# A change to a kernel

A Trainium2 kernel in raw Bass. Each change is traced through the code before it is run; then its result is given, and at the end why.

## The inputs

From the reference program:

~~~python
D_MODEL = 1024
BATCH = 1
SEQ = 1024
DEPTH = 1
DEC_BATCH = 8
DEC_SEQ = 1
PAST_LEN = 4096
PAGE_SIZE = 128
D_MIX = D_MODEL
NSA_WIDTH = D_MIX // 2
SSM_WIDTH = D_MIX - NSA_WIDTH
HEAD_DIM = 64
N_HEADS = NSA_WIDTH // HEAD_DIM
N_KV = 2
GQA = N_HEADS // N_KV
KV_WIDTH = N_KV * HEAD_DIM
N_BRANCH = 3
CMP_BLOCK = 32
SEL_BLOCK = 64
CMP_PER_SEL = SEL_BLOCK // CMP_BLOCK
N_SEL = 16
WINDOW = 512
WIN_QBLOCK = 128
SEL_QCHUNK = 32
SSM_GROUP = 16
N_SSM_GROUPS = SSM_WIDTH // SSM_GROUP
SSM_STATE = 64
N_BUCKETS = 32
MAX_DISTANCE = 128
N_MEM = 256
MEM_HEADS = 4
MEM_HEAD_DIM = 128
MEM_WIDTH = MEM_HEADS * MEM_HEAD_DIM
D_FF = -(-(8 * D_MODEL) // (3 * 256)) * 256
EPS = 1e-6
NEG = -1e30
TINY = 1e-30
FORCE = 1e4
SCALE = HEAD_DIM ** -0.5
MEM_SCALE = MEM_HEAD_DIM ** -0.5
OFF_KVC = NSA_WIDTH
OFF_KVS = OFF_KVC + 2 * KV_WIDTH
OFF_KVW = OFF_KVS + 2 * KV_WIDTH
OFF_GATE = OFF_KVW + 2 * KV_WIDTH
OFF_U = OFF_GATE + N_HEADS * N_BRANCH
IN_COLS = OFF_U + SSM_WIDTH
~~~

The reference program's inputs, by name, type and shape:

~~~text
x_prompt: float32 [1, 1024, 1024]
x_sample: float32 [8, 1, 1024]
cache_kv_cmp: float32 [1, 320, 128, 2, 2, 64]
cache_kv_sel: float32 [1, 320, 128, 2, 2, 64]
cache_kv_win: float32 [1, 8, 512, 2, 2, 64]
state_ssm_re: float32 [1, 8, 32, 64]
state_ssm_im: float32 [1, 8, 32, 64]
cache_mem_kv: float32 [1, 8, 256, 2, 4, 128]
page_table: int32 [8, 32]
mem_prompt: float32 [1, 256, 1024]
w_in: float32 [1, 1024, 1816]
w_out: float32 [1, 1024, 1024]
norm_g: float32 [1, 6, 1024]
grp_norm_g: float32 [1, 1024]
cmp_pos: float32 [1, 2, 32, 64]
cmp_proj: float32 [1, 2, 64, 64]
rel_bias: float32 [32, 8]
ssm_a_re: float32 [1, 32, 64]
ssm_a_im: float32 [1, 32, 64]
ssm_b_re: float32 [1, 32, 64, 16]
ssm_b_im: float32 [1, 32, 64, 16]
ssm_c_re: float32 [1, 32, 16, 64]
ssm_c_im: float32 [1, 32, 16, 64]
ssm_d: float32 [1, 512]
ssm_log_dt: float32 [1, 32]
glu_w: float32 [1, 512, 512]
glu_b: float32 [1, 512]
mem_norm_g: float32 [1, 1024]
xq: float32 [1, 1024, 512]
xkv: float32 [1, 1024, 1024]
xo: float32 [1, 512, 1024]
ffn_wi: float32 [1, 1024, 5632]
ffn_wo: float32 [1, 2816, 1024]
~~~

## The kernel

This version passes the check below. Parts that the changes do not touch are left out, as marked.

~~~python
from contextlib import ExitStack
from math import log, pi
import numpy as np
import concourse.bass as bass
from concourse import mybir
F32 = mybir.dt.float32
F32R = mybir.dt.float32r
I32 = mybir.dt.int32
U32 = mybir.dt.uint32
ALU = mybir.AluOpType
ACT = mybir.ActivationFunctionType
X = mybir.AxisListType.X
# ... lines 13 to 15 left out
T = 1024
NT = T // P
DB = 8
TC = T + DB
CH = TC // 3
HD = 64
NH = 8
# ... lines 23 to 41 left out
NPAIR = 16
L4 = 4
NC = T // L4
# ... lines 45 to 57 left out
QS = 4
AHEAD = 2
NPM = AHEAD + 1
VL = T + P - 1
def bucket_ranges():
    n = np.arange(T)
    big = 16 + (np.log(np.maximum(n, 16).astype(np.float32) / 16) / log(8) * 16).astype(np.int32)
    b = np.where(n < 16, n, np.minimum(big, 31))
    return [(int(v), int(np.argmax(b == v)), int(T - 1 - np.argmax(b[::-1] == v))) for v in np.unique(b)]
def token_tile(i):
    return (i * P, P) if i < NT else (T, DB)
def attention_units():
    out = []
    for i in range(NT):
        out.append((i, 0, 0, 0, 4 * (i + 1)))
        for h in range(NH):
            out.append((i, h, 1, 0, P * (i + 1)))
            k0 = max(0, i - 4) * P
            out.append((i, h, 2, k0, P * (i + 1) - k0))
    return out
SUMS_AT = 2
LINE_AT = {SUMS_AT + 3 * n: n for n in range(4 * DB)}
BETWEEN = {a + 1: [("sT", n)] for a, n in LINE_AT.items()}
BETWEEN.update({SUMS_AT + 3 * 4 * DB + 1 + 2 * b: [("sP", b)] for b in range(DB)})
BETWEEN.update({122: ["sc"], 124: ["sps", "scT"], 127: ["sov", "ix1"], 130: ["ix2"]})
def ffn_items():
    items = []
    for grp in range(NGRP):
        for k in group_tiles(grp):
            items += [("g", k), ("u", k)]
        items += [("o", grp, m) for m in range(0, 8, 2)]
    return items
def group_tiles(grp):
    return range(grp * FG, min(NF, (grp + 1) * FG))
TAIL = [("glu", 0), ("gT", 0), ("gT", 1), ("gT", 2)] + [("n0", i) for i in range(4)]
TAIL += [("glu", 1), ("gT", 3)] + [("n0", i) for i in range(4, NT)]
TAIL += [("wT", b) for b in range(DB)] + [("gT", 4), "wS", ("gT", 5), ("glu", 2), "wP", ("gT", 6), "wO", ("gT", 7), ("glu", 3)]
TAIL += [("gT", n) for n in range(8, 2 * DB)]
KV_AT = {4: 1, 8: 2, 13: 3, 18: 5, 22: 6, 26: 7}
# ... lines 97 to 102 stand in the diff
    order = []
    for i in range(NT + 1 + LAG):
        if i <= NT:
            order.append((f"b{n}", i))
        if i == 1:
            order.append(("rs", n))
        if i >= LAG:
            order.append((f"f{n}", i - LAG))
    return order
def psum_plan():
    order = ["par"] + [("n1", i) for i in range(NT + 1)] + ["C", "h0"]
    order += [("in", m, c) for m in range(4, 6) for c in range(2)]
    order += [("mn", i) for i in range(2)]
    order += [("in", m, c) for m in range(6, 8) for c in range(2)]
    order += [("mk", c) for c in range(8)]
    order += [("SA", 0)]
    for j in range(NPAIR):
        order += ([("SA", j + 1)] if j + 1 < NPAIR else []) + [("SB", j)]
    for i in range(NT + 1):
        order += [("kv", i)] + ([("kT", i - 1)] if i else [])
    order += ["cproj"]
    order += [("in", m, c) for m in range(4) for c in range(2)]
    for j in range(NPAIR):
        order += [("V", j)] + ([("bt", j - 8)] if j >= 8 else [])
    order += ["ys", "st"] + [("sst", q) for q in range(4)]
    n = len(attention_units())
    for a in range(n + AHEAD + 1):
        if a < n:
            order.append(("SC", a))
        if AHEAD <= a < n + AHEAD:
            order.append(("TR", a - AHEAD))
        if a > AHEAD:
            order.append(("PV", a - AHEAD - 1))
        order += BETWEEN.get(a, [])
    for key in TAIL:
        order += [key + (0,), key + (1,)] if key[0] == "glu" else [key]
    order += ["gS"] + [("ss", c) for c in range(2)] + ["gP", "gO", "oT0", "oT1"]
    order += [("n0", NT)]
    order += [("wo", m, c) for m in range(8) for c in range(2)]
# ... lines 142 to 158 left out
def hymba_step(nc, x_prompt, x_sample, cache_kv_cmp, cache_kv_sel, cache_kv_win, state_ssm_re, state_ssm_im,
# ... lines 160 to 167 left out
    with ctx:
        def sb(name, shape, dt=F32):
            return ctx.enter_context(nc.sbuf_tensor(name, shape, dt))
        def sem(name):
            return ctx.enter_context(nc.semaphore(name))
        ident = sb("ident", [P, P])
# ... lines 174 to 204 left out
        A = sb("A", [P, 49504])
        def at(first, *shape):
            n = int(np.prod(shape))
            v = A[:, first:first + n]
            if len(shape) == 2:
                v = v.rearrange("p (a b) -> p a b", b=shape[1])
            elif len(shape) == 3:
                v = v.rearrange("p (a b c) -> p a b c", b=shape[1], c=shape[2])
            elif len(shape) == 4:
                v = v.rearrange("p (a b c d) -> p a b c d", b=shape[1], c=shape[2], d=shape[3])
            return v
        def exact(name, first, *shape, dt=F32R):
            v = nc.alloc_sbuf_tensor_at(name, [P, int(np.prod(shape))], dt, offset=arena_at + 4 * first)[:, :]
            if len(shape) == 2:
                v = v.rearrange("p (a b) -> p a b", b=shape[1])
            return v
        qT = at(26720, 4, TC)
        vkeep = at(8224, NT, 2 * P)
        kTd = exact("kTd", 14368, 2 * NKV, T, dt=F32)
        kH = exact("kH", 33056, 2 * NKV, T)
        kL = exact("kL", 14368, 2 * NKV, T)
        qS = exact("qS", 43296, QS, P)
        U2 = at(10272, NPAIR, NC)
        summ = at(0, DB, 2 * P)
        kcTs = at(2048, DB, P)
        vcs = at(3072, DB, P)
        hT = at(18464, KD, TC)
        wkv = at(26720, KD, KVC + NG)
        gring = [at(30848, ROWS * 256), at(4128, ROWS * 256), at(6176, ROWS * 256)]
        NS = 4
        wring = at(33056, NS, KD, P)
        xin = at(0, NT + 1, D)
        junk = at(10272, D)
        uTm = at(29792, 2, TC)
        kvst = at(47488, 2, KVC + NG)
        posP = at(43872, 256)
        cprod = at(44128, 2, 256)
        prow = at(44896, P)
        drow = at(45024, P)
        dtrow = at(49376, P)
        kvS = kvst[:, NT % 2, 0:KVC]
        H = at(0, NC + 1, 2, NPAIR)
        CP = at(37152, 2, NPAIR, 5, 32)
# ... lines 248 to 253 stand in the diff
        cc = at(26720 + 1024, 2, NPAIR, 16)
        q = at(26720 + 1536, 4, NPAIR, 16)
        craw = at(26720 + 2560, 8, HD)
        h0row = at(14368, 2, 2048)
        V8 = at(46000, VL)
        prm = at(47200, 16, NPAIR)
        st_rows = at(49280, P)
        sst_rows = at(0, 4 * D)
        r1 = at(44896, 16, 2, 2 * NPAIR)
        turn = A[:, 46400:46400 + 17 * 64].rearrange("p (n a b j) -> p n a b j", n=17, a=2, b=2)
        apw = at(44896 + 1024, 15, 2, NPAIR)
        us3 = at(42656, NPAIR, DB)
        h0T = at(42784, 2, NPAIR, DB)
        hs = at(43040, 2, NPAIR, DB)
        yF = at(44896, 4, TC)
        SQ = at(44896, 4, TC)
        RS = at(41280, TC)
        oF = at(0, 4, TC)
        junkR = at(26720, D)
        dtmp = at(26720 + D, 2, D)
        scr = at(42400, 512)
        junk2 = at(29792, D)
        BT = at(18464, NH, T)
        far = at(37152, NH, P)
        Pm = at(38176, NPM, T)
        PT = at(41248, 2, T)
        hank = at(30848, 2, T)
        qz = sb("qz", [P, DB, 64])
        oN = at(10272, NT, NH * HD)
        oNT = exact("oNT", 10240, NT * 4, P, dt=F32).rearrange("p (i k) t -> p i k t", k=4)
        oST = qz[:, 0:4, 0:DB]
        wK = at(26720, DB, 4, P)
        wV = at(14368, DB, 4, P)
        kTw = at(26720, DB, 512)
        Pw = at(9192, 512)
        PTw = at(9704, 4, 64)
        Pc = at(0, P)
        PcT = at(128, 64)
        score = at(192, 64)
# ... lines 293 to 351 left out
        def slot(key):
            s = U[key] % 4
            return PS[:, 2 * s:2 * s + 2, :].rearrange("p a b -> p (a b)")
# ... lines 355 to 358 left out
        win_row = nc.dram_tensor("new_window_row", [DB, 256], F32, kind="Internal").ap()
        q_row = nc.dram_tensor("sample_memory_queries", [DB, XH * P], F32, kind="Internal").ap()
        sel_row = nc.dram_tensor("new_selected_row", [DB, 256], F32, kind="Internal").ap()
        filled = sem("filled")
        emptied = [sem(f"emptied{s}") for s in range(4)]
        w_loaded = [sem(f"w_loaded{s}") for s in range(NS)]
        consts = sem("consts")
        params = sem("params")
        x_in = [sem(f"x_in{s}") for s in range(NT + 1)]
        wkv_in = sem("wkv_in")
        pos_in = sem("pos_in")
        pblk_zero = sem("pblk_zero")
        tab_in = sem("tab_in")
        s5_arg = sem("s5_arg")
        s5_fun = sem("s5_fun")
        win_stored = sem("win_stored")
        states_staged = sem("states_staged")
        res_stat2 = sem("res_stat2")
        res_inv = sem("res_inv")
        y_sq = sem("y_sq")
        y_sum = sem("y_sum")
        mem_stat = sem("mem_stat")
        on_stat = sem("on_stat")
        oF_ready = sem("oF_ready")
        mkv_out = sem("mkv_out")
        mkv_in = sem("mkv_in")
        weighted = sem("weighted")
        b_in = sem("b_in")
        c_in = sem("c_in")
        xn_ready = sem("xn_ready")
        rt_ready = sem("rt_ready")
        kv_stored = [sem(f"kv_stored{s}") for s in range(2)]
        kv_ready = sem("kv_ready")
        prod_ready = sem("prod_ready")
        rows_saved = sem("rows_saved")
        gat = [sem(f"gat{s}") for s in range(3)]
        posB_in = sem("posB_in")
        summ_ready = sem("summ_ready")
        pline_ready = sem("pline_ready")
        pt_in = sem("pt_in")
# ... lines 399 to 404 stand in the diff
        pc_ready = sem("pc_ready")
        phys_ready = sem("phys_ready")
        line_ready = sem("line_ready")
        v8_out = sem("v8_out")
        V64_in = sem("V64_in")
        hank_in = [sem(f"hank_in{s}") for s in range(2)]
        far_ready = sem("far_ready")
        k_hi = sem("k_hi")
        k_lo = sem("k_lo")
        q_hi = sem("q_hi")
        q_lo = sem("q_lo")
        c_raw = sem("c_raw")
        dve_gate = sem("dve_gate")
        exp_ready = sem("exp_ready")
        nbuf_in = sem("nbuf_in")
        vs_ready = sem("vs_ready")
        pw_raw = sem("pw_raw")
        pw_exp = sem("pw_exp")
        pw_ready = sem("pw_ready")
        oS_ready = sem("oS_ready")
        y_ready = sem("y_ready")
        gelu_ready = sem("gelu_ready")
        sq_ready = sem("sq_ready")
        m_ready = sem("m_ready")
        on_ready = sem("on_ready")
        x1_in = sem("x1_in")
        grow_in = sem("grow_in")
        res_stat = sem("res_stat")
        res_sum = sem("res_sum")
        res_norm = sem("res_norm")
        mem_in = sem("mem_in")
        mem_norm = sem("mem_norm")
        vm_in = sem("vm_in")
        kst_in = [sem(f"kst_in{s}") for s in range(DB)]
        qrow_ready = sem("qrow_ready")
        qrow_out = sem("qrow_out")
        qB_in = sem("qB_in")
        kq_ready = sem("kq_ready")
        kq_summed = sem("kq_summed")
        sx_raw = sem("sx_raw")
# ... lines 445 to 463 left out
        dve_own = sem("dve_own")
        act_own = sem("act_own")
        pool_own = sem("pool_own")
        def full(eng, key):
            eng.wait_ge(filled, U[key] + 1)
        def read_out(eng, key):
            eng.wait_ge(emptied[U[key] % 4], U[key] // 4 + 1)
        def free(ins, key):
            ins.then_inc(emptied[U[key] % 4], 1)
        class Own:
            def __init__(self, eng, s):
                self.eng, self.sem, self.n = eng, s, 0
            def step(self, ins):
                ins.then_inc(self.sem, 1)
                self.n += 1
            def settle(self):
                self.eng.wait_ge(self.sem, self.n)
            def then(self, ins):
                self.step(ins)
                self.settle()
# ... lines 484 to 529 left out
        def _(sp):
# ... lines 531 to 534 left out
            def state_parameters():
                with nc.allow_non_contiguous_dma(reason="rows of 16 numbers"):
                    for part, src in enumerate((ssm_b_re, ssm_b_im)):
                        sp.dma_start(braw[:, part], src[0].rearrange("(j a) p i -> (a p) j i", a=2)).then_inc(b_in, 16)
                for part, src in enumerate((ssm_c_re, ssm_c_im)):
                    sp.dma_start(craw[:, 4 * part:4 * part + 4],
                                 src[0].rearrange("(q g) i p -> (g i) q p", g=8)).then_inc(c_in, 16)
                for part, src in enumerate((state_ssm_re, state_ssm_im)):
                    sp.dma_start(h0row[0:DB, part], src[0].rearrange("b g p -> b (g p)")).then_inc(c_in, 16)
# ... lines 544 to 556 left out
            for it, (src, kt, _) in enumerate(stream):
# ... lines 558 to 575 left out
                elif it == first_glu:
                    sp.wait_ge(rows_saved, 64)
# ... lines 578 to 596 left out
        def _(pe):
# ... lines 598 to 602 left out
            def mm(out, lhsT, rhs, start=True, stop=True):
                return nc.tensor.matmul(out, lhsT=lhsT, rhs=rhs, start=start, stop=stop, skip_group_check=True)
            def tr(out, in_):
                b, n = in_.base_partition(), in_.shape[0]
                return nc.tensor.transpose(out, in_, ident[b:b + n, b:b + n])
            def add_tr(out, in_, start, stop):
                return nc.tensor.matmul(out, lhsT=in_, rhs=ident[:, :], is_transpose=True, start=start, stop=stop,
# ... lines 610 to 615 left out
            def dense(stage, tiles, kts, rhs):
                for m in tiles:
# ... lines 618 to 622 left out
                    for n, kt in enumerate(kts):
                        w = next_weights()
                        for kk in range(kt):
                            r = rhs(k)
                            for c in range(3):
                                ins = mm(outs[c], w[:, kk], r[:, c * CH:(c + 1) * CH], k == 0, k == last)
# ... lines 629 to 631 left out
            def exact_products(outs, wh, wl, xh, xl, first, last):
                for n, (w, x) in enumerate(((wl, xh), (wh, xl), (wh, xh))):
                    for c in range(3):
                        ins = mm(outs[c], w, x[:, c * CH:(c + 1) * CH], first and n == 0, last and n == 2)
# ... lines 636 to 650 left out
            def kv_transposes(i):
# ... lines 652 to 655 left out
                for c in range(2):
                    ins = mm(s[:, 256 + 4 * c:260 + 4 * c], cprod[:, i % 2, c * P:(c + 1) * P], block_of[:, :])
# ... lines 658 to 666 left out
            for part in range(2):
                for j in range(NPAIR):
                    c = (part * NPAIR + j) * DB
                    ins = tr(s[:, c:c + DB], h0row[0:DB, part, j * P:(j + 1) * P])
# ... lines 671 to 683 left out
            for c in range(8):
                w = next_weights()
                s = open_(("mk", c))
                for i in range(2):
                    for k in range(KD):
                        ins = mm(s[:, i * P:(i + 1) * P], memT[:, k, i * P:(i + 1) * P], w[:, k], k == 0, k == KD - 1)
                ins.then_inc(filled, 1)
            def s5_matrices(j):
                s = open_(("SA", j))
                for part in range(2):
                    tr(s[:, part * P:(part + 1) * P], WT[:, part, j])
                for l in range(L4):
                    for part in range(2):
                        ins = mm(s[32 * l:32 * l + 32, 512 + 32 * l:640], WT[:, part, j, 96:P],
                                 CP[:, part, j, 0:L4 - l].rearrange("p k c -> p (k c)"), part == 0, part == 1)
                ins.then_inc(filled, 1)
            pe.wait_ge(s5_built, 1)
            pe.wait_ge(u_moved, 1)
            s5_matrices(0)
            for j in range(NPAIR):
                if j + 1 < NPAIR:
                    s5_matrices(j + 1)
                read_out(pe, ("SA", j))
                s = open_(("SB", j))
                for part in range(2):
                    mm(s[:, part * NC:(part + 1) * NC], Wm[j % 2][:, part], U2[:, j])
                for part in range(2):
                    mm(s[:, 512 + part * DB:512 + (part + 1) * DB], Wm[j % 2][96:P, part], us3[96:P, j])
                mm(s[:, 528:528 + NC], Tm[j % 2], U2[:, j]).then_inc(filled, 1)
            pe.wait_ge(wkv_in, 16)
            for i in range(NT + 1):
                c0, n = token_tile(i)
                s = open_(("kv", i))
                for k in range(KD):
                    mm(s[0:n, 0:512], hT[:, k, c0:c0 + n], wkv[:, k, 0:512], k == 0, k == KD - 1)
                    ins = mm(s[0:n, 512:KVC + NG], hT[:, k, c0:c0 + n], wkv[:, k, 512:KVC + NG], k == 0, k == KD - 1)
                ins.then_inc(filled, 1)
                if i:
                    kv_transposes(i - 1)
            read_out(pe, ("kT", NT - 1))
            s = open_("cproj")
            mm(s[:, 0:32], pblk[:, 0], csum[:, 0])
            mm(s[0:32, 32:32 + P], csum[:, 1], pblk[:, 1]).then_inc(filled, 1)
# ... lines 727 to 736 stand in the diff
                    pe.wait_ge(hank_in[h % 2], 16 * (h // 2 + 1))
                    s = open_(("bt", h))
                    for c in range(2):
                        ins = mm(s[:, c * 512:(c + 1) * 512], flip[:, :], hank[:, h % 2, c * 512:(c + 1) * 512])
                    ins.then_inc(filled, 1)
            pe.wait_ge(hs_ready, 1)
            s = open_("ys")
            for j in range(NPAIR):
                q, m = j % 4, j // 4
                for part in range(2):
                    ins = mm(s[32 * q:32 * q + 32, m * DB:(m + 1) * DB], CP[:, part, j, 0], hs[:, part, j],
                             part == 0, part == 1)
            ins.then_inc(filled, 1)
            s = open_("st")
            tr(s[0:32, 0:P], H[:, NC].rearrange("p a j -> p (a j)")).then_inc(filled, 1)
            for q in range(4):
                s = open_(("sst", q))
                for n in range(8):
                    r = q * 8 + n
                    ins = tr(s[0:DB, n * P:(n + 1) * P], hs[:, r // NPAIR, r % NPAIR])
                ins.then_inc(filled, 1)
            def compressed_branch(key):
                if key[0] == "sT":
                    n = key[1]
                    pe.wait_ge(weighted, n + 1)
                    s = open_(key)
                    for c in range(2):
                        for r in range(ROWS):
                            ins = add_tr(s[:, c * P:(c + 1) * P], gring[n % 3][:, r * 256 + c * P:r * 256 + (c + 1) * P],
                                         r == 0, r == ROWS - 1)
                    ins.then_inc(filled, 1)
                elif key[0] == "sP":
                    b = key[1]
                    pe.wait_ge(summ_ready, b + 1)
                    s = open_(key)
                    mm(s[:, 0:P], pblk[:, 0], summ[:, b, 0:P])
                    mm(s[:, P:2 * P], summ[:, b, P:2 * P], pblk[:, 1]).then_inc(filled, 1)
                elif key == "sc":
                    read_out(pe, ("sP", DB - 1))
# ... lines 776 to 778 left out
                    for b in range(DB):
                        ins = mm(s[0:64, 0:P], qz[:, b], kcTs[:, b], b == 0, b == DB - 1)
                    ins.then_inc(filled, 1)
                elif key == "sps":
                    pe.wait_ge(pc_ready, 1)
                    s = open_(key)
                    mm(s[0:64, 0:P], same[:, :], Pc[0:64]).then_inc(filled, 1)
# ... lines 786 to 788 left out
                elif key == "sov":
                    read_out(pe, "scT")
                    s = open_(key)
                    for b in range(DB):
                        ins = mm(s[:, b * 8:b * 8 + 8], vcs[:, b], PcT[:, b * 8:b * 8 + 8])
# ... lines 794 to 798 left out
                elif key == "ix2":
                    read_out(pe, "ix1")
                    s = open_(key)
                    mm(s[0:SL, 0:64], spread[:, :], p15[0:SLOTS]).then_inc(filled, 1)
            n_at = len(AT)
            for a in range(n_at + AHEAD + 1):
                if a < n_at:
# ... lines 806 to 808 left out
                    if br == 0:
                        for h in range(NH):
                            lo, c = 64 * (h % 2), 512 * (h % 2) + h // 2 * CB
                            ins = mm(s[:, c:c + nk], qT[lo:lo + 64, h // 2, i * P:(i + 1) * P],
                                     kcT[lo:lo + 64, h // GQ, 0:nk])
                    else:
# ... lines 815 to 820 left out
                        for c in range(0, nk, 512):
                            w = min(512, nk - c)
                            mm(s[:, c:c + w], qS[:, u % QS], kL[:, n, k0 + c:k0 + c + w], True, False)
                            ins = mm(s[:, c:c + w], qS[:, u % QS], kH[:, n, k0 + c:k0 + c + w], False, True)
# ... lines 825 to 839 left out
                if t >= 0:
# ... lines 841 to 844 left out
                    if br == 0:
                        for h in range(NH):
                            g = h // GQ
                            ins = mm(s[:, h * HD:(h + 1) * HD], PT[0:nk, t % 2, h * P:(h + 1) * P],
                                     vc[0:nk, g * HD:(g + 1) * HD])
                    else:
                        tiles, c = nk // P, (br - 1) * P + g * HD
                        for n in range(tiles):
                            ins = mm(s[:, 0:HD], PT[:, t % 2, n * P:(n + 1) * P], vkeep[:, k0 // P + n, c:c + HD],
# ... lines 854 to 866 left out
            def sample_tail(key):
                if key[0] == "glu":
                    dense("glu", [key[1]], [4], lambda k: yF[:, k])
# ... lines 870 to 887 left out
                elif key == "wS":
# ... lines 889 to 891 left out
                    for b in range(DB):
                        ins = mm(s[0:64, 0:512], qz[:, b], kTw[:, b], b == 0, b == DB - 1)
# ... lines 894 to 900 left out
                elif key == "wO":
                    read_out(pe, "wP")
                    s = open_("wO")
                    for b in range(DB):
                        for j in range(4):
                            ins = mm(s[:, b * 8:b * 8 + 8], wV[:, b, j], PTw[:, j, b * 8:b * 8 + 8], j == 0, j == 3)
# ... lines 907 to 912 left out
            for b in range(DB):
                for half in range(2):
                    ins = mm(s[0:64, half * 512:half * 512 + 4 * SK], qz[:, b],
# ... lines 916 to 918 left out
            for c in range(2):
                s = open_(("ss", c))
                for n in range(2 - c):
                    for k in range(4):
                        c0 = (2 * c + n) * CH
                        ins = mm(chunked(("ss", c))[:, n], ones[:, :], SQ[:, k, c0:c0 + CH], k == 0, k == 3)
# ... lines 925 to 933 left out
            for n in range(2 * DB):
                b, g = n // 2, n % 2
                c = b * 8 + 4 * g
                for r in range(ROWS):
                    ins = mm(s[64 * g:64 * g + 64, c:c + 4], Vs[0:SK, n, r], PTs[0:SK, r, c:c + 4],
# ... lines 939 to 973 left out
            def residual(n):
# ... lines 975 to 977 left out
                for i in range(NT + 1 + LAG):
                    if i <= NT:
                        residual_transposes(n, i)
                    if i == 1:
                        pe.wait_ge(y_sum, 7 * n)
                        s = open_(("rs", n))
                        for k in range(NT + 1):
                            c0, r = token_tile(k)
                            ins = mm(s[0:r, k:k + 1], ysum[n][:, c0:c0 + r], ones[:, 0:1])
# ... lines 987 to 1011 left out
            def sample_memory(key):
                if key == "xR":
# ... lines 1014 to 1016 left out
                    for h in range(XH):
                        ins = tr(s[0:DB, h * P:(h + 1) * P], q2T[:, h, T:TC])
# ... lines 1019 to 1031 left out
                elif key == "xO":
# ... lines 1033 to 1035 left out
                    for a in range(2):
                        for i in range(2):
                            for j in range(4):
                                ins = mm(s[32 * j:32 * j + 32, a * 512:(a + 1) * 512], PTxs[:, i], Vm[:, 4 * a + j, i],
# ... lines 1040 to 1050 left out
            for i in range(NT + 3):
                if i < NT:
                    s = open_(("XS", i))
                    for h in range(XH):
                        ins = mm(s[:, h * NM:(h + 1) * NM], q2T[:, h, i * P:(i + 1) * P], mkT[:, h])
# ... lines 1056 to 1063 left out
                if i >= 3:
# ... lines 1065 to 1067 left out
                    for h in range(XH):
                        for c in range(2):
                            ins = mm(s[:, h * P:(h + 1) * P], mkv[:, c, 512 + h * P:512 + (h + 1) * P],
# ... lines 1071 to 1080 left out
            for it, tile in enumerate(ffn):
                pe.wait_ge(w_lo, NWO + it + 1)
                wh, wl = wH[it % 2], wL[it % 2]
                if tile[0] != "o":
# ... lines 1085 to 1091 left out
                    continue
# ... lines 1093 to 1112 left out
        def _(pool):
            own = Own(pool, pool_own)
            g = nc.gpsimd
            own.step(g.memset(ident[:, :], 0.0))
# ... lines 1117 to 1122 left out
            own.settle()
            g.affine_select(out=ident[:, :], in_=ident[:, :], compare_op=ALU.not_equal, fill=1.0, base=0,
# ... lines 1125 to 1134 left out
            own.settle()
# ... lines 1136 to 1141 left out
            own.settle()
# ... lines 1143 to 1150 left out
            for bucket, d0, d1 in bucket_ranges():
                own.step(g.tensor_copy(V8[0:NH, T - 1 - d1:T - d0],
                                       tab[:, bucket:bucket + 1].to_broadcast([NH, d1 - d0 + 1])))
            own.step(g.memset(V8[0:NH, T:VL], NEG))
            own.settle()
            pool.dma_start(bias_dram, V8[0:NH]).then_inc(v8_out, 16)
            pool.wait_ge(v8_out, 16)
            pool.dma_start(V64[:, :], bass.AP(bias_dram.tensor, T - 1 - WIN, [[0, DB], [VL, NH], [1, WIN + 1]]))\
                .then_inc(V64_in, 16)
            for i in range(NT + 1):
                pool.wait_ge(kv_ready, i + 1)
                if i < NT:
                    rows = slice(i * P, (i + 1) * P)
                    k = kvst[:, i % 2]
                    done = kv_stored[i % 2]
                    pool.dma_start(p_kv_cmp[0, 0, rows].rearrange("s c g d -> s (c g d)"), k[:, 0:256]).then_inc(done, 16)
                    pool.dma_start(p_kv_sel[0, 0, rows].rearrange("s c g d -> s (c g d)"), k[:, 256:512]).then_inc(done, 16)
                    if i >= NT - WIN // P:
                        w = slice(i * P - (T - WIN), (i + 1) * P - (T - WIN))
                        pool.dma_start(p_kv_win[0, 0, w].rearrange("s c g d -> s (c g d)"), k[:, 512:768]).then_inc(done, 16)
                else:
                    pool.dma_start(s_kv_cmp[0, :, 0].rearrange("b c g d -> b (c g d)"), kvS[0:DB, 0:256]).then_inc(rows_saved, 16)
                    pool.dma_start(s_kv_sel[0, :, 0].rearrange("b c g d -> b (c g d)"), kvS[0:DB, 256:512]).then_inc(rows_saved, 16)
                    pool.dma_start(sel_row, kvS[0:DB, 256:512]).then_inc(rows_saved, 16)
                    pool.dma_start(win_row, kvS[0:DB, 512:768]).then_inc(rows_saved, 16)
            def bias_rows(h):
                pool.dma_start(hank[:, h % 2], bass.AP(bias_dram.tensor, h * VL, [[1, P], [1, T]]))\
# ... lines 1178 to 1202 left out
            for h in range(2, NH):
                full(pool, ("bt", h - 2))
                bias_rows(h)
            full(pool, ("bt", NH - 1))
# ... lines 1207 to 1216 left out
            read_out(pool, ("bt", NH - 1))
            for h in range(NH):
                g.affine_select(out=far[:, h], in_=BT[:, h, T - P - WIN:T - WIN], compare_op=ALU.is_gt, fill=NEG,
# ... lines 1220 to 1270 left out
            pool.wait_ge(rows_saved, 64)
            pool.wait_ge(kv_stored[0], 16 * (2 * 4 + 2))
            pool.wait_ge(kv_stored[1], 16 * (2 * 4 + 2))
        @block.scalar
        def _(act):
            own = Own(act, act_own)
            a_ = nc.scalar
            def f(out, in_, func=ACT.Copy, **kw):
                return a_.activation(out, in_, func, **kw)
# ... lines 1280 to 1288 left out
            act.dma_start(drow[0:NPAIR].rearrange("j (l c) -> j l c", l=L4),
                          bass.AP(ssm_d.tensor, 0, [[32, NPAIR], [0, L4], [1, 32]])).then_inc(params, 16)
# ... lines 1291 to 1309 left out
            for half in range(2):
                for part in range(2):
                    s = slot("C")[0:HD, part * 512:part * 512 + 512]\
                        .rearrange("p (q g i) -> p q g i", g=2, i=16)[:, :, half]
                    ins = f(cc[64 * half:64 * half + 64, part], s)
                    free(ins, "C") if half and part else own.step(ins)
# ... lines 1316 to 1334 left out
                read_out(act, ("mk", c))
            act.dma_start(p_mem_kv[0, 0].rearrange("(i p) c h d -> p i (c h d)", p=P), mkv_new).then_inc(mkv_out, 16)
            def s5_out(j):
                key = ("SA", j)
                full(act, key)
                if j >= 2:
                    full(act, ("SB", j - 2))
                s = slot(key)
                own.step(f(Wm[j % 2].rearrange("p a c -> p (a c)"), s[:, 0:256]))
                for l in range(L4):
                    ins = f(Tm[j % 2][32 * l:32 * l + 32, 32 * l:P], s[32 * l:32 * l + 32, 512 + 32 * l:640])
                    free(ins, key) if l == L4 - 1 else own.step(ins)
            for j in range(NPAIR):
                s5_out(j)
            for i in range(NT + 1):
                n = token_tile(i)[1]
                full(act, ("kv", i))
                if i >= 2:
                    u = i // 2
                    act.wait_ge(kv_stored[i % 2], 16 * (2 * u + max(0, u - 2)))
                    act.wait_ge(prod_ready, i - 1)
                    full(act, ("kT", i - 2))
                f(kvst[0:n, i % 2, 0:KVC], slot(("kv", i))[0:n, 0:KVC]).then_inc(kv_ready, 1)
                free(f(gates[0:n, i], slot(("kv", i))[0:n, KVC:KVC + NG], ACT.Sigmoid), ("kv", i))
                if i >= 1:
                    kt = i - 1
                    key = ("kT", kt)
                    full(act, key)
                    s = slot(key)[:, 0:256].rearrange("p (a t) -> p a t", a=2)
                    for half in range(2):
                        for g in range(NKV):
                            own.step(f(kTd[64 * half:64 * half + 64, g::NKV, kt * P:(kt + 1) * P], s[64 * g:64 * g + 64]))
                    free(f(csum[:, :, 4 * kt:4 * kt + 4], slot(key)[:, 256:264].rearrange("p (a t) -> p a t", a=2)), key)
            full(act, "cproj")
            for half in range(2):
                for g in range(NKV):
                    own.step(f(kcT[64 * half:64 * half + 64, g], slot("cproj")[64 * g:64 * g + 64, 0:32]))
            free(f(vc[:, :], slot("cproj")[0:32, 32:32 + P]), "cproj")
            for m in range(4):
# ... lines 1374 to 1382 stand in the diff
            act.wait_ge(own.sem, own.n)
            act.sem_inc(states_staged, 1)
            for q_ in range(4):
                key = ("sst", q_)
                full(act, key)
                free(f(sst_rows[0:DB, q_ * D:(q_ + 1) * D], slot(key)[0:DB]), key)
            for q_ in range(4):
                read_out(act, ("sst", q_))
            act.sem_inc(states_staged, 1)
            def softmax_rows(n, src_ready, stat, x, s, scale=SC):
                act.wait_ge(src_ready, n)
                f(x, x, ACT.Exp, bias=st[0:s, 33:34], scale=scale, accum_out=st[0:s, 34:35]).then_inc(stat, 1)
            def compressed_branch(key):
                if key[0] == "sP":
                    b = key[1]
                    full(act, key)
                    own.step(f(kcTs[:, b], slot(key)[:, 0:P]))
                    free(f(vcs[:, b], slot(key)[:, P:2 * P]), key)
                elif key == "sps":
                    softmax_rows(1, pw_raw, pw_exp, Pc[0:64], 64)
                elif key == "scT":
                    full(act, key)
                    free(f(PcT, slot(key)[:, 0:64]), key)
                elif key == "sov":
                    full(act, key)
                    free(f(osT[:, 0], slot(key)[:, 0:64]), key)
                elif key == "ix1":
                    full(act, key)
                    free(f(p15[0:SLOTS], slot(key)[0:SLOTS, 0:64]), key)
            def weights_hi(n):
                item, it = split[n]
                act.wait_ge(w_loaded[it % NS], 16 * (it // NS + 1))
                if n >= 2:
                    full(act, last_unit(split[n - 2][0]))
                size = group_size(item)
                f(parts_at(n)[0][:, 0:size], wRaw[:, it % NS, 0:size]).then_inc(w_hi, 1)
            act.wait_ge(y_ready, 1)
            f(yF, yF, ACT.Gelu_apprx_tanh).then_inc(gelu_ready, 1)
            act.wait_ge(states_out, 64)
# ... lines 1422 to 1508 left out
            for k in range(4):
                f(mH[k][:, 0:T].rearrange("p (i t) -> p i t", t=P), oNT[:, :, k]).then_inc(m_hi, 1)
# ... lines 1511 to 1523 left out
            f(mAH[:, :, T:TC], oST).then_inc(mt_hi, 1)
# ... lines 1525 to 1648 left out
        def _(dve):
# ... lines 1650 to 1653 left out
            def cmul(out_re, out_im, a, b, t, neg_im=False):
# ... lines 1655 to 1658 left out
                own.settle()
# ... lines 1660 to 1666 left out
                own.settle()
# ... lines 1668 to 1715 left out
            own.settle()
            own.step(tt(prm[:, 9], prm[:, 9], prm[:, 10], ALU.add))
            own.step(v.tensor_scalar(prm[:, 11], ab[:, 0], -1.0, None, ALU.add))
            own.settle()
# ... lines 1720 to 1724 left out
            own.settle()
            own.step(tt(prm[:, 12], prm[:, 12], prm[:, 13], ALU.add))
            own.step(tt(prm[:, 14], prm[:, 14], prm[:, 15], ALU.subtract))
            own.settle()
            own.step(tt(co[:, 0], prm[:, 12], prm[:, 9]))
            own.step(tt(co[:, 1], prm[:, 14], prm[:, 9]))
            own.settle()
# ... lines 1732 to 1739 left out
            own.settle()
            own.step(v.tensor_copy(tinyf[:, 1:2], tiny[:, 1:2]))
            own.step(v.tensor_copy(tinyf[:, 2:3], tiny[:, 2:3]))
            own.settle()
            own.step(v.tensor_scalar(tinyf[:, 3:4], tinyf[:, 1:2], 4.0, None, ALU.mult))
            own.settle()
            for k in range(4):
                own.step(v.tensor_scalar(tinyf[:, 4 + k:5 + k], tinyf[:, 3:4], float(k), None, ALU.add))
            own.settle()
# ... lines 1749 to 1758 left out
            own.step(v.memset(CP, 0.0))
# ... lines 1760 to 1767 left out
            for l in range(L4):
                pw = apow[:, L4 - 1 - l]
# ... lines 1770 to 1772 left out
            def states_in(m):
                for c in range(2):
                    read_out(dve, ("in", 4 + m, c))
                for q_ in range(4):
                    src = uTm[32 * q_:32 * q_ + 32, m % 2]
                    for l in range(L4):
                        own.step(v.tensor_copy(U2[32 * l:32 * l + 32, 4 * m + q_], src[:, l:T:L4]))
                    own.step(v.tensor_copy(us3[96:P, 4 * m + q_], src[:, T:TC]))
                own.settle()
                v.tensor_copy(uS[:, m], uTm[:, m % 2, T:TC]).then_inc(uT_ready, 1)
            states_in(0)
            read_out(dve, "C")
            for k in range(5):
# ... lines 1786 to 1792 left out
                cmul(halves(lambda g: CP[:, 0, :, k, 16 * g:16 * g + 16]),
                     halves(lambda g: CP[:, 1, :, k, 16 * g:16 * g + 16]),
# ... lines 1795 to 1801 left out
            own.then(v.memset(H[:, 0], 0.0))
            for j in range(NPAIR):
# ... lines 1804 to 1806 left out
                own.step(v.tensor_copy(H[:, 1:NC + 1, :, j].rearrange("p c a -> p a c"),
                                       s[:, 0:512].rearrange("p (a c) -> p a c", a=2)))
                own.step(v.tensor_copy(hs[:, :, j], s[:, 512:528].rearrange("p (a b) -> p a b", a=2)))
                free(v.scalar_tensor_tensor(U2[:, j], U2[:, j], d_rows[:, j:j + 1], s[:, 528:528 + NC],
                                            ALU.mult, ALU.add), key)
            read_out(dve, ("SB", NPAIR - 1))
            own.settle()
# ... lines 1814 to 1826 left out
            own.settle()
# ... lines 1828 to 1830 left out
            Hm = H[:, 1:NC + 1].rearrange("p (m n) a j -> p m n a j", n=16)
            for n, power in enumerate([(apow[:, 4, 0], apow[:, 4, 1]), (apow[:, 5, 0], apow[:, 5, 1])]
                                      + [apw_(n) for n in range(15)]):
                own.step(v.tensor_copy(turn[:, n, 0, 0], power[0]))
                own.step(v.tensor_copy(turn[:, n, 1, 1], power[0]))
                own.step(v.tensor_copy(turn[:, n, 1, 0], power[1]))
                own.step(v.tensor_scalar(turn[:, n, 0, 1], power[1], -1.0, None, ALU.mult))
            own.settle()
            def advance(dst, src, n, m):
                shape = [P, m, 2, 2 * NPAIR]
                mat = turn[:, n].rearrange("p a b j -> p a (b j)").unsqueeze(1).to_broadcast(shape)
                own.then(tt(r1[:, 0:m],
                            src.rearrange("p m b j -> p m (b j)").unsqueeze(2).to_broadcast(shape), mat))
                own.then(tt(dst, dst, r1[:, 0:m, :, 0:NPAIR], ALU.add))
                own.then(tt(dst, dst, r1[:, 0:m, :, NPAIR:], ALU.add))
            kv_rows(0)
            for n in range(1, 16):
                advance(Hm[:, :, n], Hm[:, :, n - 1], 0, 16)
                if n in KV_AT:
                    kv_rows(KV_AT[n])
            for m in range(1, 16):
                advance(Hm[:, m:m + 1, 15], Hm[:, m - 1:m, 15], 1, 1)
            kv_rows(4)
            for n in range(15):
                advance(Hm[:, 1:16, n], Hm[:, 0:15, 15], 2 + n, 15)
                if 16 + n in KV_AT:
                    kv_rows(KV_AT[16 + n])
            sb4 = [P, NPAIR, DB]
            t = [r1[:, 2 * n:2 * n + 2].rearrange("p m a j -> p (m a j)").rearrange("p (j b) -> p j b", b=DB)
                 for n in range(4)]
            abr, abi = bcast(ab[:, 0], sb4), bcast(ab[:, 1], sb4)
            own.step(tt(t[0], h0T[:, 0], abr))
            own.step(tt(t[1], h0T[:, 1], abi))
            own.step(tt(t[2], h0T[:, 1], abr))
            own.step(tt(t[3], h0T[:, 0], abi))
            own.settle()
            own.step(tt(t[0], t[0], t[1], ALU.subtract))
            own.step(tt(t[2], t[2], t[3], ALU.add))
            own.settle()
            own.step(tt(hs[:, 0], hs[:, 0], t[0], ALU.add))
            own.step(tt(hs[:, 1], hs[:, 1], t[2], ALU.add))
# ... lines 1872 to 1877 stand in the diff
            for h in range(NH):
                g = h // GQ
                lo = 64 * (h % 2)
# ... lines 1881 to 1890 stand in the diff
                for l in range(L4):
                    ins = tt(yF[32 * q_:32 * q_ + 32, m, l:T:L4], slot(key)[32 * l:32 * l + 32, 0:NC],
                             U2[32 * l:32 * l + 32, j], ALU.add)
                    free(ins, key) if l == L4 - 1 else own.step(ins)
            full(dve, "ys")
            for m in range(4):
                ins = v.scalar_tensor_tensor(yF[:, m, T:TC], uS[:, m], cols[:, 68 + m:69 + m],
                                             slot("ys")[:, m * DB:(m + 1) * DB], ALU.mult, ALU.add)
                free(ins, "ys") if m == 3 else own.step(ins)
            read_out(dve, "ys")
            dve.sem_inc(y_ready, 1)
            def softmax_in(out, x, bias, release=None):
                ins = v.tensor_tensor_reduce(out=out, in0=x, in1=bias, scale=1.0, scalar=FLOOR, op0=ALU.add,
                                             op1=ALU.max, accum_out=st[0:64, 32:33])
                if release:
                    free(ins, release)
                    read_out(dve, release)
                v.tensor_scalar(st[0:64, 33:34], st[0:64, 32:33], -SC, None, ALU.mult).then_inc(pw_raw, 1)
            def softmax_out(n, x):
                dve.wait_ge(pw_exp, n)
                own.then(v.tensor_scalar(st[0:64, 35:36], st[0:64, 34:35], TINY, None, ALU.max))
                own.then(v.reciprocal(st[0:64, 36:37], st[0:64, 35:36]))
                return v.tensor_scalar(x, x, st[0:64, 36:37], None, ALU.mult)
            def weigh_line(n):
                k = n // DB
                dve.wait_ge(gat[n % 3], 16 * (n // 3 + 1))
                dve.wait_ge(posB_in, 32 * (k + 1))
                r = gring[n % 3].rearrange("p (r c g d) -> p (r c) g d", r=ROWS, c=2, g=2)
                tt(r, r, posB.rearrange("p r (c d) -> p (r c) d", c=2).unsqueeze(2)
                   .to_broadcast([P, 2 * ROWS, NKV, HD])).then_inc(weighted, 1)
            def add_line(n):
                k, b = n // DB, n % DB
                key = ("sT", n)
                full(dve, key)
                if k == 0:
                    free(v.tensor_copy(summ[:, b], slot(key)[:, 0:256]), key)
                else:
                    read_out(dve, ("sT", n - DB))
                    free(tt(summ[:, b], summ[:, b], slot(key)[:, 0:256], ALU.add), key)
                if k == 3:
                    read_out(dve, key)
                    dve.sem_inc(summ_ready, 1)
            def compressed_branch(key):
                if key == "sc":
# ... lines 1935 to 1938 left out
                    own.settle()
                    softmax_in(Pc[0:64], slot("sc")[0:64, 0:P], cbias[0:64], "sc")
                elif key == "sps":
# ... lines 1942 to 1950 left out
                    own.settle()
# ... lines 1952 to 1958 left out
                    own.settle()
# ... lines 1960 to 1962 left out
                    own.settle()
# ... lines 1964 to 1981 left out
            for a in range(n_at + AHEAD + 1):
# ... lines 1983 to 1997 left out
                if a < n_at:
# ... lines 1999 to 2005 left out
                    x0 = T - P - i * P
                    mx = st[:, r:r + 1]
                    start, done = -SC * FLOOR, 0
                    if br == 0:
                        pm = Pm[:, a % NPM, 0:NH * nk].rearrange("p (h n) -> p h n", n=nk)
                        for odd in range(2):
                            ins = tt(pm[:, 4 * odd:4 * odd + 4],
                                     s[:, 512 * odd:512 * odd + 4 * CB].rearrange("p (h n) -> p h n", n=CB)[:, :, 0:nk],
                                     BT[:, odd::2, x0 + CB - 1::CB][:, :, 0:nk], ALU.add)
                            free(ins, key) if odd else own.step(ins)
                        own.settle()
# ... lines 2017 to 2020 left out
                    else:
                        bias = BT[:, h, x0 + k0:x0 + k0 + nk]
# ... lines 2023 to 2032 left out
                if t + 1 >= 0 and t + 1 < n_at:
                    own.settle()
# ... lines 2035 to 2055 left out
                if t + 1 >= 0 and t + 1 < n_at:
                    own.settle()
# ... lines 2058 to 2092 left out
            own.settle()
# ... lines 2094 to 2099 left out
            own.settle()
# ... lines 2101 to 2122 left out
            own.then(tt(oF, oF, yF))
# ... lines 2124 to 2139 left out
            for k in range(4):
                dve.wait_ge(m_hi, 1 + k)
                own.step(tt(mAL[:, k, 0:T].rearrange("p (i t) -> p i t", t=P), oNT[:, :, k],
                            mH[k][:, 0:T].rearrange("p (i t) -> p i t", t=P), ALU.subtract))
            weights_lo(0)
            own.settle()
# ... lines 2146 to 2159 left out
            own.settle()
# ... lines 2161 to 2169 left out
            tt(mAL[:, :, T:TC], oST, mAH[:, :, T:TC], ALU.subtract).then_inc(m_lo, 1)
# ... lines 2171 to 2241 left out
            def sample_memory(key):
# ... lines 2243 to 2250 left out
                elif key == "xD":
                    full(dve, key)
                    for a in range(2):
                        for h in range(XH):
                            c = a * (XH * P + 4 * XH) + h * (P + 1)
                            ins = v.tensor_copy(q2T[:, h, T + 4 * a:T + 4 * a + 4], slot(key)[:, c:c + 109:36])
# ... lines 2257 to 2323 left out
_OUTPUTS = [(1, T, D), (DB, 1, D), (1, 1, T, 2, NKV, HD), (1, 1, T, 2, NKV, HD), (1, 1, WIN, 2, NKV, HD),
# ... lines 2325 to 2340 left out
~~~

## The check

Each version is built for the chip and then run in the instruction-level simulator with its race detector on. The run must end, and the outputs must be finite and agree with the reference within bounds. A version can fail by a data race, a semaphore race, a deadlock, NaN or inf, wrong values, a read of memory that it has not written, or a refusal by the build. The simulator fills memory that was never written with NaN and refuses most reads of bytes that still belong to an earlier tile.

## Change 1, to the kernel above

~~~diff
--- before.py
+++ after.py
@@ -97,6 +97,8 @@
 def unit_number(i, h, br):
     return i * (2 * NH + 1) + (2 * h + br if br else 0)
 LAG = 3
+EARLY = 10
+ACT_PAIRS = range(3, NPAIR, 2)
 SAMPLE_MEM = {0: ["xR"], NT: ["xS"], NT + 2: ["xP", "xO", "xD"]}
 MEM_SUMS = {3: [0], 4: [1], 5: [2, 3], 6: [4, 5], 7: [6, 7]}
 def residual_plan(n):
@@ -248,6 +250,8 @@
         Tm = [at(42272, P), at(43296, P)]
         Wm = [at(42400, 2, P), at(43424, 2, P)]
         posB = at(43872, ROWS, P)
+        state_rows = [at(c, 2, NC) for c in (45928, 46440, 46960, 47472, 47992, 48504, 42272, 43296, 43872, 44384)]
+        state_rows += [at(18464 + 5 * T + n * 2 * NC, 2, NC) for n in range(NPAIR - len(state_rows))]
         WT = at(44896, 2, NPAIR, P)
         bb = at(26720, 2, NPAIR, 16)
         braw = at(26720 + 512, 2, NPAIR, 16)
@@ -399,6 +403,8 @@
         s5_built = sem("s5_built")
         s5_states = sem("s5_states")
         hs_ready = sem("hs_ready")
+        rows_early = sem("rows_early")
+        rows_late = sem("rows_late")
         u_moved = sem("u_moved")
         uT_ready = sem("uT_ready")
         qz_ready = sem("qz_ready")
@@ -727,10 +733,16 @@
             dense("in", range(4), [KD], lambda k: hT[:, k])
             pe.wait_ge(s5_states, 1)
             for j in range(NPAIR):
+                if j < EARLY:
+                    pe.wait_ge(rows_early, j + 1)
+                else:
+                    pe.wait_ge(rows_late, j - EARLY + 1)
                 s = open_(("V", j))
+                if j in ACT_PAIRS:
+                    mm(s[:, 0:NC], ident[:, :], U2[:, j], True, False)
                 for part in range(2):
-                    ins = mm(s[:, 0:NC], CP[:, part, j, 1:5].rearrange("p k c -> p (k c)"), H[:, 0:NC, part, j],
-                             part == 0, part == 1)
+                    ins = mm(s[:, 0:NC], CP[:, part, j, 1:5].rearrange("p k c -> p (k c)"), state_rows[j][:, part],
+                             part == 0 and j not in ACT_PAIRS, part == 1)
                 ins.then_inc(filled, 1)
                 if j >= 8:
                     h = j - 8
@@ -1374,9 +1386,21 @@
                 dense_out("in", m, qT[:, m])
             own.settle()
             f(kH, kTd).then_inc(k_hi, 1)
-            for h in range(NH):
-                full(act, ("bt", h))
-                free(f(BT[:, h], slot(("bt", h))), ("bt", h))
+            act.wait_ge(s5_states, 1)
+            for j in range(EARLY, NPAIR):
+                f(state_rows[j], H[:, 0:NC, :, j].rearrange("p c a -> p a c")).then_inc(rows_late, 1)
+            for j in range(NPAIR):
+                if j in ACT_PAIRS:
+                    key = ("V", j)
+                    full(act, key)
+                    for l in range(L4):
+                        ins = f(yF[32 * (j % 4):32 * (j % 4) + 32, j // 4, l:T:L4], slot(key)[32 * l:32 * l + 32, 0:NC])
+                        free(ins, key) if l == L4 - 1 else own.step(ins)
+                if j >= 8:
+                    h = j - 8
+                    full(act, ("bt", h))
+                    free(f(BT[:, h], slot(("bt", h))), ("bt", h))
+            own.settle()
             full(act, "st")
             own.step(f(st_rows[0:32], slot("st")[0:32, 0:P]))
             free(f(tinyf[0:32, 8:9], slot("st")[0:32, 0:1]), "st")
@@ -1872,6 +1896,12 @@
             own.settle()
             dve.sem_inc(s5_states, 1)
             dve.sem_inc(hs_ready, 1)
+            full(dve, "cproj")
+            dve.wait_ge(kv_stored[0], 16 * (2 * 4 + 2))
+            dve.wait_ge(kv_stored[1], 16 * (2 * 4 + 2))
+            dve.wait_ge(rows_saved, 64)
+            for j in range(EARLY):
+                v.tensor_copy(state_rows[j], H[:, 0:NC, :, j].rearrange("p c a -> p a c")).then_inc(rows_early, 1)
             for m in range(4):
                 for c in range(2):
                     read_out(dve, ("in", m, c))
@@ -1881,10 +1911,9 @@
                 ins = v.tensor_copy(qz[64 * g:64 * g + 64].rearrange("p b c -> p (b c)")[:, h::72],
                                     qT[lo:lo + 64, h // 2, T:TC])
                 own.step(ins) if h < NH - 1 else ins.then_inc(qz_ready, 1)
-            dve.wait_ge(kv_stored[0], 16 * (2 * 4 + 2))
-            dve.wait_ge(kv_stored[1], 16 * (2 * 4 + 2))
-            dve.wait_ge(rows_saved, 64)
             for j in range(NPAIR):
+                if j in ACT_PAIRS:
+                    continue
                 key = ("V", j)
                 full(dve, key)
                 q_, m = j % 4, j // 4
~~~

### Trace

1. Hunks in diff order.
 - Constants: `EARLY = 10`; `ACT_PAIRS` = 3, 5, 7, 9, 11, 13, 15.
 - `state_rows`: sixteen views of `A`, each `[P, 2, 256]`, 512 words.
 - Semaphores `rows_early` and `rows_late`.
 - PE: V units wait for rows, read `state_rows[j]` instead of `H`, and for `ACT_PAIRS` first add `U2` through `ident`.
 - ACT: waits `s5_states`, writes rows 10 to 15, drains the V units of `ACT_PAIRS` into `yF`, copies `bt`, settles.
 - DVE: waits for `cproj`, `kv_stored` and `rows_saved`, writes rows 0 to 9.
 - DVE: the old waits go and `ACT_PAIRS` are skipped.

2. Addresses of the rows. Row 0 is 45928..46440, row 1 46440..46952, row 2 46960..47472, row 3 47472..47984, row 4 47992..48504, row 5 48504..49016. Row 6 is 42272..42784, row 7 43296..43808, row 8 43872..44384, row 9 44384..44896. Late rows start at 18464 + 5120 = 23584 and end at 26656. `hT` ends at 26720, so nothing spills into `qT`. No rows overlap each other.

3. Do the early rows destroy live data? `turn` (46400..47488), `apw` (45920..46400) and `prm` (47200..47456) are used by DVE before its own `own.settle()` and `sem_inc(s5_states, 1)`, and the row writes come after that settle. `kvst` (47488..49072) is read by the Pool DMAs, by PE transposes and by DVE products. The moved waits are 16*(2*4+2) = 160 on each `kv_stored`: each slot has four two-DMA tiles and two window stores, 10 DMAs, so 160 is the full total. `rows_saved` 64 is four DMAs, the full total. The PE reads end before `cproj`, since PE does `read_out(pe, ("kT", NT - 1))` first. `full(dve, "cproj")` covers them, and also `cprod` at 44128..44640 under rows 8 and 9.

4. Rows 6 and 7 cover `Tm`, `Wm` and `us3` (42656..42784). Their PE readers are the SB units; DVE has consumed SB 15 and done `read_out(dve, ("SB", NPAIR - 1))`. `h0T` (42784) and `hs` (43040..43296) lie exactly between rows 6 and 7. `CP` ends at 42272, where row 6 starts. These bytes are free.

5. Could `yF` writes hit rows still to be read? `yF[m]` starts at 44896 + 1032m: 44896, 45928, 46960, 47992. Pairs 0..3 write `yF[0]`, with no row in it. Pair 4 writes `yF[1]`, holding rows 0 and 1, after V4 is filled, so V0 and V1 are finished. Pair 8 writes `yF[2]` with rows 2 and 3; pair 12 writes `yF[3]` with rows 4 and 5. ACT's pairs 5, 9, 13 follow the same rule through `full(act, key)`. For j=3, ACT writes where `r1` was; its last DVE use precedes `s5_states`, which ACT has waited on.

6. Late rows over `hT`. ACT writes them after `dense_out` for m 0 to 3, which has consumed the last `in` products, the last readers of `hT`. Over `BT`: `BT[5]` holds rows 10 and 11, `BT[6]` rows 12 and 13, `BT[7]` rows 14 and 15. ACT writes `BT[5]` after `full(act, ("bt", 5))`, issued on PE after V13; `BT[6]` after V14; `BT[7]` after V15. MATMULs complete in program order (the Trainium skill, TensorE page), so each row is read before it is overwritten.

7. Semaphore counts. `rows_early` gets 10 increments from DVE; V0 waits 1, V9 waits 10. `rows_late` gets 6 from ACT; V10 waits 1, V15 waits 6. Each has one producer, finishing in order, so no mixed increments meet a wait.

8. Can the engines lock? PE reaches V0 after dense `in`; DVE needs `cproj`, earlier on PE, and stores that depend only on the kv loop. ACT's late rows need `s5_states` and no V unit. Then V3, V5, V7, `bt` 0, V9, `bt` 1 is ACT's order; PE issues V8, `bt` 0, V9, `bt` 1. DVE takes V0, V1, V2, V4. With four slots V7 needs V3 freed, by ACT, which waits only on V3. At the end PE issues V15, `bt` 7, `ys`, and ACT takes V15 then `bt` 7. No cycle appears.

9. `emptied` is now incremented on V slots by two engines. PE opens a slot only after its previous user was emptied, so increments on one slot are serial. ACT and DVE read one slot only in turn, with PE's reopening of it between them, and each slot is two whole banks, so units in different slots share no bank.

10. Is the arithmetic the same? For j=3 the first product is `ident.T @ U2[:, 3]` with start True, stop False; part 0 has start `True and False` = False and adds; part 1 stops. The 256 columns sit inside one bank, and `first_mm` comes only on the first. `U2` is final, since PE waited `s5_states`. The old form added `U2` on DVE from the same partitions 32l. For even j start is on part 0 as before. `H[:, 0:NC, :, j]` rearranged to `p a c` has the shape of `state_rows[j]`, and `[:, part]` is the old operand made contiguous.

11. ACT's last quarter of V15 carries `free`, not an own step, so is `own.settle()` enough before the Gelu read of `yF`? The order V15, `bt` 7, `ys`, `st`, `sst` 0 puts `sst` 0 in V15's slot. PE opens it only after that `free`, and ACT does `full(act, ("sst", 0))` before the Gelu. It closes there. DVE's own pieces are followed by `read_out(dve, "ys")` and `y_ready`.

12. `H` now has DVE and ACT readers. `sst_rows` at 0..4096 overwrites it from ACT after `sst` 0 is filled, which follows all V units and hence both row semaphores. The gather rings 1 and 2 and `summ` lie there too; the first ring lies over `hank`, free only after `bt` 7.

13. What else may write rows 7, 8, 9 before V7 to V9? `qS` is exactly 43296..43808. Its attention writer is not printed. `posB` is 43872..44896, exactly rows 8 and 9. Its load is not printed either: it may sit in lines 1178 to 1202 or 1207 to 1216 of Pool, or in SP's stream. If it waited only on `cproj`, its DMA would race rows 8 and 9; if it follows `full(pool, ("bt", NH - 1))`, all V reads are behind it. The printed lines do not decide this.

14. Legality: DVE and ACT copies are fp32 in SBUF; ACT reads PSUM and writes SBUF at 32-partition starts, as both memories allow. PE operands are fp32 SBUF. `ident` is complete long before.

15. Weighing: reuse of `yF`, `kvst` and `BT` bytes closes, counts and order close, and values agree. The riskiest new access is rows 8 and 9 over `posB`, resting on an unseen load; among printed ones it is ACT's `BT[5]` write, closed by `full(act, ("bt", h))`. The forecast is a pass, with a data race on `posB` or `qS` as the remaining danger.

Verdict before the run: it passes the check (chance of passing: 73 in 100).

### Result

The version passed the check. It also gave the right result on a Trainium2 chip.

## Why change 1 passed

A near version failed with a data race:

~~~text
RaceCondition: Single-core race (core 0)
READ(A) without proper synchronization with prior op WRITE(A) which is DVE instruction #618, but this READ is only synchronized with DVE instructions through #615.
Prior Instruction I-15417 : DVE TensorTensor wait:S[dve_own]>=564 out=[dt.float32@A_set+896:[[49504, 128], [512, 15], [1, 32]]] in=[dt.float32@A_set+896:[[49504, 128], [512, 15], [1, 32]], dt.float32@A_set+44912:[[49504, 128], [32, 30], [1, 16]]] op=AluOpType.add  update:S[dve_own]++1
[cut]
~~~

From that version to this one:

~~~diff
--- before.py
+++ after.py
@@ -1387,4 +1387,5 @@
             own.settle()
             f(kH, kTd).then_inc(k_hi, 1)
+            act.wait_ge(s5_states, 1)
             for j in range(EARLY, NPAIR):
                 f(state_rows[j], H[:, 0:NC, :, j].rearrange("p c a -> p a c")).then_inc(rows_late, 1)
~~~

ACT now copies late columns straight out of `H` into `state_rows[10]` to `state_rows[15]`. DVE is still advancing `H` in place until `own.settle()` and `dve.sem_inc(s5_states, 1)`. In the kernel before the change, the V products read `H` on PE, behind `pe.wait_ge(s5_states, 1)`. That wait orders PE and does nothing for ACT's reads. The line that keeps ACT right is its own `act.wait_ge(s5_states, 1)`.

The near version lacks exactly that line, and its run reports a READ(A) ordered with DVE only through #615 against a write #618. The named write starts at A+896 with 15 blocks of 32 words, 512 apart. `Hm` starts at word 32, so 32 + 512 + 32*11 = 896, which is `Hm[:, 1:16, 11]`. Its second input, 44912, is `r1` plus 16, the second add of `advance`. The message is cut before the reader; it is likely the first late-row copy, since only the wait differs.

The rule comes from the code and the message: each engine that reads `H` needs its own wait that reaches DVE's finished update. The skill's overview agrees that engines synchronize only through semaphores. DVE's early copies come after its `own.settle()`.

The trace in hindsight. The forecast was right. Steps 5 and 8 mention that ACT waits on `s5_states`, but use it for the old `r1` bytes and for deadlock. Step 12 notes the new ACT reader of `H` without asking what orders it after DVE's `advance` writes, the risk the near version shows. Step 15 names `BT[5]` and `posB` as the riskiest accesses instead.

Step 13 rests on left-out lines for the `posB` load and the `qS` writer; the simulator pass reports no race there, and the chip run gave the right result. Step 3 omits `V8`, which reaches from 46000 to 47151 under rows 0, 1 and 2; Pool's later `rows_saved` stores, issued after its wait on `v8_out`, cover the store that reads it.

To carry over. When a read of a buffer moves to another engine, find the last write of that buffer and check that the new engine itself has a wait reaching it, since the old reader's wait does not by itself order the new reader.
